# A change to a kernel

A Trainium2 kernel in raw Bass. Each change is traced through the code before it is run; then its result is given, and at the end why.

## The inputs

From the reference program:

~~~python
D_MODEL = 1024
BATCH = 1
SEQ = 512
DEPTH = 2
GRID_W = 64
CTX_LEN = 256
HEAD_DIM = 64
N_GROUPS = 4
MIX_WIDTH = D_MODEL
GROUP_WIDTH = MIX_WIDTH // N_GROUPS
GROUP_HEADS = GROUP_WIDTH // HEAD_DIM
Q_BLOCK = 128
ROPE_THETA = 10000.0
NORM_EPS = 1e-6
NEG_INF = -1e30
GQA_KV_HEADS = 2
MLA_Q_RANK = D_MODEL // 4
MLA_KV_RANK = D_MODEL // 8
MLA_NOPE_DIM = 64
MLA_ROPE_DIM = 32
MLA_V_DIM = GROUP_WIDTH // GROUP_HEADS
RWKV_DECAY_LORA = 64
RWKV_ICLR_LORA = 64
RWKV_GATE_LORA = 160
RWKV_GN_EPS = 64e-5
SWA_KV_HEADS = 2
WINDOW = 128
D_FF = 4 * D_MODEL
A_COLS = GROUP_WIDTH + 2 * GQA_KV_HEADS * HEAD_DIM
B_COLS = MLA_Q_RANK + MLA_KV_RANK + MLA_ROPE_DIM
C_COLS = 3 * GROUP_WIDTH + RWKV_DECAY_LORA + RWKV_ICLR_LORA + RWKV_GATE_LORA
D_COLS = GROUP_WIDTH + 2 * SWA_KV_HEADS * HEAD_DIM
IN_COLS = A_COLS + B_COLS + C_COLS + D_COLS
IN_CUTS = (A_COLS, A_COLS + B_COLS, A_COLS + B_COLS + C_COLS)
kernel_name = 'hybrid_parallel_group_flow_block'
~~~

The reference program's inputs, by name, type and shape:

~~~text
x: float32 [1, 512, 1024]
c: float32 [1, 1024]
ctx: float32 [1, 256, 1024]
c_ctx: float32 [1024]
w_mod: float32 [2, 1024, 6144]
b_mod: float32 [2, 6144]
g_pre_mix: float32 [2, 1024]
g_post_mix: float32 [2, 1024]
g_pre_mlp: float32 [2, 1024]
g_post_mlp: float32 [2, 1024]
w_in: float32 [2, 1024, 2496]
gqa_q_norm: float32 [2, 64]
gqa_k_norm: float32 [2, 64]
mla_q_norm: float32 [2, 256]
mla_kv_norm: float32 [2, 128]
mla_w_uq: float32 [2, 256, 384]
mla_w_ukv: float32 [2, 128, 512]
rwkv_mu: float32 [2, 1056]
rwkv_w0: float32 [2, 2, 256]
rwkv_w2: float32 [2, 2, 64, 256]
rwkv_a0: float32 [2, 2, 256]
rwkv_a2: float32 [2, 2, 64, 256]
rwkv_k_k: float32 [2, 2, 256]
rwkv_k_a: float32 [2, 2, 256]
rwkv_r_k: float32 [2, 4, 64]
rwkv_g2: float32 [2, 160, 256]
rwkv_ln_w: float32 [2, 256]
rwkv_ln_b: float32 [2, 256]
swa_sink: float32 [2, 4]
w_out: float32 [2, 1024, 1024]
w_mlp1: float32 [2, 1024, 4096]
w_mlp2: float32 [2, 4096, 1024]
~~~

## The kernel

This version passes the check below. Parts that the changes do not touch are left out, as marked.

~~~python
from contextlib import ExitStack
import concourse.bass as bass
from concourse import mybir
import numpy as np
ALU = mybir.AluOpType
ACT = mybir.ActivationFunctionType
AX = mybir.AxisListType
F32 = mybir.dt.float32
BF16 = mybir.dt.bfloat16
F32R = mybir.dt.float32r
ds = bass.ds
P = 128
DM = 1024
KT = DM // P
LAT = 512
CTX = 256
TOK = LAT + CTX
NBL, NBC = LAT // P, CTX // P
NB = NBL + NBC
DEPTH = 2
NZ = 20
NMOD = 48
SLOTS = 4
SLAB = 1024
FFG = 4
F_IN = NMOD // SLOTS
F_OUT = F_IN + NZ // SLOTS
F_MLP = F_OUT + KT // SLOTS
FILLS = F_MLP + 2 * FFG * KT // SLOTS
T_OUT = NZ // SLOTS
T_MLP = T_OUT + KT // SLOTS
TILES = T_MLP + 2 * FFG * KT // SLOTS
EPS = 1e-6
GN_EPS = 64e-5
DECAY = 0.6065306597126334
CH = 64
LEVELS = (2, 4, 8, 16, 32)
NEG = -1e30
A_Q, A_K, A_V, D_Q, D_K, D_V, C_Q, C_KV = 0, 2, 3, 4, 6, 7, 8, 10
R_R, R_K, R_V, R_WA, R_GL, R_MISC = 11, 13, 15, 17, 18, 19
PC = {}
# ... lines 42 to 47 left out
NPC = _at
K_ID, K_ONES, K_BD, K_ROT64, K_ROT96 = range(5)
NKF = 5
MASKS_DIR = 2 + 2 + len(LEVELS)
NKM = 2 * MASKS_DIR
W_QB, W_KB, W_VB, W_VA, W_VD = 0, 3072, 6144, 7680, 8448
W_ROPE, W_WMASK, W_UQ, W_UKV = 9472, 11520, 13056, 13824
W_P, W_PT, W_QT = 14336, 15872, 17408
W_U, W_KD, W_G, W_LN = 0, 0, 3072, 17920
W_SCR, SCR = 4608, 6144
W_W2A2, W_G2A, W_G2B, W_SMASK, W_SG, W_A, W_RN = 6400, 7424, 7680, 7936, 8704, 11776, 14848
W_ST = W_SCR + 2 * SCR
WORK = 18432
W_HI, W_LO, W_SPLIT = 0, KT * TOK, 14336
def backbone(nc, xT_d, cT_d, pcol_d, constf_d, constm_d, rope_d, wmask_d, wmod_d, win_d, wout_d, w1_d, w2_d,
             uq_d, ukv_d, w2a2_d, g2_d, ln_d, smask_d, out_d):
    with ExitStack() as ctx:
        place = {}
        def sb(name, cols, dt=F32):
            place[name] = nc.sbuf_base
            return ctx.enter_context(nc.sbuf_tensor(name, [P, cols], dt))
        def sem(name):
            return ctx.enter_context(nc.semaphore(name))
        xT = sb("xT", KT * TOK)
        hT = sb("hT", KT * TOK)
        zT = sb("zT", NZ * TOK)
# ... lines 74 to 86 left out
        ps = ctx.enter_context(nc.psum_tensor("ps", [P, 4096], F32))
        xv = xT[:, :].rearrange("p (k t) -> p k t", k=KT)
# ... lines 89 to 91 left out
        gv = gain[:, :].rearrange("p (n k s) -> p n k s", n=4, s=2)
# ... lines 93 to 96 left out
        def wv(at, *dims):
            n = int(np.prod(dims))
            if len(dims) == 1:
                return work[:, at:at + n]
            if len(dims) == 2:
                return work[:, at:at + n].rearrange("p (a b) -> p a b", a=dims[0])
            return work[:, at:at + n].rearrange("p (a b c) -> p a b c", a=dims[0], b=dims[1])
# ... lines 104 to 110 left out
        qa, qd = (zT[:, t * TOK:t * TOK + 4 * P].rearrange("p (h t) -> p h t", h=4) for t in (C_Q, C_Q + 1))
# ... lines 112 to 114 left out
        def parts(name, over, at, cols):
            return nc.alloc_sbuf_tensor_at(name, [P, cols], F32R, offset=place[over] + 4 * at)
# ... lines 117 to 126 left out
        h1 = zv[:, 2 * KT:2 * KT + 2, :]
        yT = zv[:, 0:KT, :]
        sq = zv[:, KT:2 * KT, :]
        NS, RS = 3400, 2560
        rs = ps[:, RS:RS + TOK]
        rcol = small[:, 80:80 + NB]
        AS, ASPREAD = 2900, (1024, 2048, 0, 3072, 1024)
        KS, BONUS = 3844, 3900
# ... lines 135 to 143 left out
        G = []
# ... lines 145 to 161 left out
        def mask(g, k, n=1):
            o = (g * MASKS_DIR + k) * P
            return km[:, o:o + n * P]
# ... lines 165 to 168 left out
        s_slab = [sem(f"s_slab{q}") for q in range(SLOTS)]
        s_used = [sem(f"s_used{q}") for q in range(SLOTS)]
        s_tile = [sem(f"s_tile{q}") for q in range(SLOTS)]
# ... lines 172 to 176 left out
        s_sq = sem("s_sq")
        s_ssq = sem("s_ssq")
        s_acc = sem("s_acc")
# ... lines 180 to 185 left out
        s_xup = sem("s_xup")
        s_ev = sem("s_ev")
        s_ev2 = sem("s_ev2")
        s_h1 = sem("s_h1")
        s_dve = sem("s_dve")
        s_pool = sem("s_pool")
        s_atab = sem("s_atab")
# ... lines 193 to 196 left out
        s_psp = sem("s_psp")
        s_pn = sem("s_pn")
        s_pair = sem("s_pair")
        s_paire = sem("s_paire")
# ... lines 201 to 206 left out
        s_qz = sem("s_qz")
# ... lines 208 to 234 left out
        def pair(name):
            return [sem(f"{name}{g}") for g in range(2)]
# ... lines 237 to 249 left out
        s_out = sem("s_out")
        def streams(l):
            return ((NBL, 0), (NBC, NBL)) if l < DEPTH - 1 else ((NBL, 0),)
        SQ = 3 * KT
        SCAN = ((NBC, NBL), (NBL, 0))
        def segs(l, mixed):
            if l == DEPTH - 1 and mixed:
                return ((0, 0, LAT),)
            return ((0, 0, LAT), (1, LAT, TOK))
        class Chain:
            def __init__(self, eng, s):
                self.eng, self.s, self.n, self.i, self.per, self.mark = eng, s, 0, None, 0, 0
            def link(self, ins):
                ins.then_inc(self.s, 1)
                self.n += 1
                if self.i is None:
                    self.eng.wait_ge(self.s, self.n)
                else:
                    self.eng.wait_ge(self.s, self.i * self.per + self.n)
            def enter(self, i, per):
                self.i, self.per, self.mark = i, per, self.n
            def leave(self, trips):
                assert self.n - self.mark == self.per, (self.n - self.mark, self.per)
                self.n = self.mark + trips * self.per
                self.i = None
        ROPES = [("kr", R_MISC)] + [(64, tile) for tile in (A_Q, A_Q + 1, A_K, D_Q, D_Q + 1, D_K)] + [("q", h) for h in range(4)]
        HEADS = [(h, h // 2, slice(64 * (h % 2), 64 * (h % 2) + 64)) for h in range(4)]
        def own_half(o, half):
            return ps[:, o:o + 512].rearrange("p (f c) -> p f c", f=2)[:, :, half * 192:half * 192 + 64]
        block = ctx.enter_context(nc.Block())
        @block.sync
        def _(sp):
            sp.dma_start(cT[:, :], cT_d).then_inc(s_const, 16)
            sp.dma_start(pcol[:, :].rearrange("p (l n) -> p l n", l=DEPTH),
                         pcol_d.rearrange("l p n -> p l n")).then_inc(s_const, 16)
            sp.dma_start(kf[:, :], constf_d).then_inc(s_const, 16)
            used = [0]
            def stream(src, first, n):
                with sp.Fori(0, n // SLOTS) as i:
                    for q in range(SLOTS):
                        sp.wait_ge(s_used[q], 1 + used[0] + i)
                        sp.dma_start(slab[:, q * SLAB:(q + 1) * SLAB],
                                     src[ds(first + i * SLOTS + q, 1), :, :].rearrange("a p n -> (a p) n")
                                     ).then_inc(s_slab[q], 16)
                used[0] += n // SLOTS
            for l in range(DEPTH):
                stream(wmod_d, l * NMOD, NMOD // 4)
                if l == 0:
                    for k in range(KT):
                        sp.dma_start(xv[:, k, :], xT_d[:, k, :]).then_inc(s_x, 16)
                stream(wmod_d, l * NMOD + NMOD // 4, 3 * NMOD // 4)
                if l == 0:
                    sp.dma_start(zT[:, 0:NKM * P], constm_d).then_inc(s_maskraw, 16)
                stream(win_d, l * NZ, NZ)
                stream(wout_d, l * KT, KT)
                with sp.Fori(0, FFG) as i:
                    for half, src in ((0, w1_d), (1, w2_d)):
                        for k in range(KT):
                            q = k % SLOTS
                            sp.wait_ge(s_used[q], 1 + i * 4 + (used[0] + 2 * half + k // SLOTS))
                            sp.dma_start(slab[:, q * SLAB:(q + 1) * SLAB],
                                         src[ds(i * KT + (l * FFG * KT + k), 1), :, :].rearrange("a p n -> (a p) n")
                                         ).then_inc(s_slab[q], 16)
                used[0] += 4 * FFG
            sp.wait_ge(s_xup, DEPTH * 2 * KT)
            sp.dma_start(out_d, xv[:, :, 0:LAT]).then_inc(s_out, 16)
            sp.wait_ge(s_out, 16)
        @block.gpsimd
        def _(pool):
            ch = Chain(pool, s_pool)
            for first in (s_S, s_ev, s_ev2, s_modrow, s_P, s_pta, s_ptd, s_on, s_h1, *s_used, *s_tile, *s_y, *s_kv, *s_Sn, *s_AR, *s_BK,
                          *s_ye, *s_Us):
                pool.sem_inc(first, 1)
            def split(q, fill, tile, hi_done=None):
                src = slab[:, q * SLAB:(q + 1) * SLAB]
                if hi_done is None:
                    pool.wait_ge(s_slab[q], (fill + 1) * 16)
                    pool.wait_ge(s_tile[(q - 2) % SLOTS], tile + (2 if q >= 2 else 1))
                    pool.sem_inc(s_sawslab, 1)
                    ch.link(pool.tensor_copy(whi[q % 2], src))
                else:
                    pool.wait_ge(s_whi, hi_done)
                pool.tensor_tensor(wlo[q % 2], src, whi[q % 2], ALU.subtract).then_inc(s_used[q], 1)
            def splits(n, per, fill, tile, hi=None):
                with pool.Fori(0, n) as i:
                    ch.enter(i, per * SLOTS if hi is None else per * SLOTS // 2)
                    for j in range(per):
                        for q in range(SLOTS):
                            k = j * SLOTS + q - KT
                            done = None if hi is None or k < 0 else i * KT + (hi + k + 1)
                            split(q, i * per + (fill + j), i * per + (tile + j), done)
                    ch.leave(n)
            for l in range(DEPTH):
                pool.wait_ge(s_modT, l + 1)
                for dst, src in ((rope, rope_d), (wmask, wmask_d), (uq, uq_d[l]), (ukv, ukv_d[l])):
                    pool.dma_start(dst, src).then_inc(s_atab, 16)
                pool.memset(vD[:, 0, :], 0.0)
                pool.memset(vD[:, 5, :], 0.0).then_inc(s_pads, 1)
                splits(NZ // SLOTS, 1, FILLS * l + F_IN, TILES * l)
                pool.wait_ge(s_pair, 12 * l + 2)
                pool.memset(zv[:, D_V, 0:P], 0.0)
                pool.memset(zv[:, D_V, P + LAT:TOK], 0.0).then_inc(s_pads, 1)
                pool.wait_ge(s_pair, 12 * (l + 1))
                pool.wait_ge(s_roped, 11 * l + 7)
                pool.wait_ge(s_pads, 2 * (l + 1))
                nbs = zv[:, A_V, :]
                for i in range(NBL):
                    pool.wait_ge(s_S, 1 + (l * NB + i) * 12)
                    pool.tensor_copy(kwin, zv[:, D_V, i * P:i * P + 384]).then_inc(s_kw, 1)
                    for k in range(9)[i * 3:i * 3 + 3]:
                        z = zv[:, R_R + k, :]
                        ch.link(pool.tensor_tensor(nbs[:, 1:TOK - 1], z[:, 0:TOK - 2], z[:, 2:TOK], ALU.add))
                        pool.tensor_copy(nbs[:, 0:1], z[:, 1:2])
                        pool.tensor_copy(nbs[:, TOK - 1:TOK], z[:, TOK - 2:TOK - 1])
# ... lines 364 to 366 left out
                        ch.link(pool.tensor_tensor(nbs, nbs, omm[:, 9 + k:10 + k].to_broadcast([P, TOK]), ALU.mult))
                        ch.link(pool.tensor_tensor(z, z, nbs, ALU.add))
                pool.sem_inc(s_shift, 1)
                pool.wait_ge(s_on, 1 + 12 * (l * NB + (NB if l == 0 else NBL)))
# ... lines 371 to 377 left out
                for f in range(2):
                    ch.link(pool.tensor_tensor(bonus_in[:, f, :], kd[:, f, :], kd[:, 2 + f, :], ALU.add))
                    pool.tensor_tensor(bonus_in[:, f, :], bonus_in[:, f, :], zv[:, R_R + f, :],
                                       ALU.mult).then_inc(s_bonin, 1)
                pool.wait_ge(s_prep, 5 * l + 5)
                step0 = NB * l
                for n, b0 in SCAN:
                    with pool.Fori(0, n) as i:
                        ch.enter(i, 2)
                        for g in range(2):
                            r = G[g]
# ... lines 389 to 391 left out
                            pool.wait_ge(s_y[g], 1 + i + step0)
                            pool.tensor_tensor(r["bt"], bh[:, 2 * g:2 * g + 2, ds(off, P)], r["ei"], ALU.mult)
                            pool.tensor_tensor(r["kt"], kd[:, 2 * g:2 * g + 2, ds(off, P)], r["ei"],
                                               ALU.mult).then_inc(s_BK[g], 1)
                            pool.tensor_copy(r["vs"], zT[:, ds(vof + 8 * TOK, 256)]).then_inc(s_V[g], 1)
                        for g in range(2):
                            r = G[g]
                            pool.wait_ge(s_msk[g], (i + step0) * 3 + 1)
                            pool.wait_ge(s_kv[g], 1 + (i + step0) * 2)
                            ch.link(pool.tensor_tensor(
                                r["tt"], r["abr"][:, :, 0:P],
                                mask(g, 3).unsqueeze(1).to_broadcast([P, 4, P]), ALU.mult))
                            pool.tensor_tensor(r["tt"], r["tt"], ident.unsqueeze(1).to_broadcast([P, 4, P]),
                                               ALU.add).then_inc(s_tti[g], 1)
                        ch.leave(n)
                    step0 = step0 + n
                pool.wait_ge(s_rout, 2 * (l + 1))
                splits(KT // SLOTS, 1, FILLS * l + F_OUT, TILES * l + T_OUT)
                splits(FFG, 4, FILLS * l + F_MLP, TILES * l + T_MLP, FFG * KT * l)
                t = TOK if l < DEPTH - 1 else LAT
                for k in range(1, KT):
                    pool.wait_ge(s_sq, SQ * l + 2 * KT + k + 1)
                    ins = pool.tensor_tensor(sq[:, 0, 0:t], sq[:, 0, 0:t], sq[:, k, 0:t], ALU.add)
                    if k < KT - 1:
                        ch.link(ins)
                ins.then_inc(s_acc, 1)
        @block.scalar
        def _(act):
            nc_ = nc.scalar
            def par(l, name, k=0):
                return pcol[:, l * NPC + PC[name] + k:l * NPC + PC[name] + k + 1]
            act.wait_ge(s_const, 48)
            nc_.activation(silu[:, :], cT[:, :], ACT.Sigmoid).then_inc(s_silu, 1)
            def squares(l, which, src):
                t = TOK if l < DEPTH - 1 else LAT
                for k in range(KT):
                    if which == 2:
                        act.wait_ge(s_xup, 16 * l + k + 1)
                    else:
                        act.wait_ge(s_ev2, 1 + 32 * l + 24 + k + 1)
                    nc_.activation(sq[:, k, 0:t], src[:, k, 0:t], ACT.Square).then_inc(s_sq, 1)
            def root(n, nb):
                act.wait_ge(s_ssq, n + 1)
                nc_.activation(rcol[:, 0:nb], ps[:, NS:NS + nb], ACT.Sqrt, scale=1.0 / DM,
                               bias=eps[:, 0:1]).then_inc(s_rt, 1)
            def first_parts(l, which):
                for k in range(KT):
                    act.wait_ge(s_xn, 16 * l + 4 * which + k + 1)
                    if which == 0:
                        ins = nc_.activation(pre_hi[0][:, k, :], hv[:, k, :], ACT.Copy)
                    else:
                        for s, a, b in segs(l, True):
                            ins = nc_.activation(pre_hi[2][:, k, a:b], hv[:, k, a:b], ACT.Identity,
                                                 bias=mv[:, 24 + k, s:s + 1])
                    ins.then_inc(s_h, 1)
            for l in range(DEPTH):
                def modulation(first):
                    with act.Fori(0, 6) as i:
                        act.wait_ge(s_used[3], 1 + i + (FILLS * l + first + 1))
                        nc_.activation(work[0:2, ds(i * 512 + first * 512, 512)], ps[0:2, 3584:4096],
                                       ACT.Copy).then_inc(s_modrow, 1)
# ... lines 453 to 457 left out
                with act.Fori(0, NZ // SLOTS) as i:
                    for q in range(SLOTS):
                        act.wait_ge(s_tile[q], 1 + i + (TILES * l + 1))
                        nc_.activation(zT[:, ds(i * (SLOTS * TOK) + q * TOK, TOK)],
                                       ps[:, (q % 2) * 1024:(q % 2) * 1024 + TOK], ACT.Copy).then_inc(s_ev, 1)
                act.wait_ge(s_ev, 1 + 60 * l + NZ)
                for n, tile in enumerate((A_Q, A_Q + 1, A_K, C_Q, C_Q + 1, C_KV)):
                    nc_.activation(work[:, n * TOK:(n + 1) * TOK], zv[:, tile, :], ACT.Square).then_inc(s_psq, 1)
# ... lines 466 to 469 left out
                for n in range(12):
# ... lines 471 to 483 left out
                    else:
                        ins = nc_.activation(wv(W_VB + 1024, 512), ps[:, o:o + 512], ACT.Copy)
                    ins.then_inc(s_paire, 1)
                act.wait_ge(s_roped, 11 * l + 1)
                nc_.activation(kB[64:96], zv[64:96, R_MISC, :].unsqueeze(1).to_broadcast([32, 4, TOK]),
# ... lines 489 to 502 left out
                        def exps(h):
                            act.wait_ge(s_nm, it * 12 + (h + 1))
                            masked = h >= 8 and b0 == 0
                            w = 640 if masked else nk * P
                            if h >= 2:
                                act.wait_ge(s_T, it * 12 + (h - 1))
                            src = prob[:, h % 2, 0:w] if masked else ps[:, (h % 2) * 1024:(h % 2) * 1024 + w]
                            nc_.activation(prob[:, h % 2, 0:w], src, ACT.Exp, bias=small[:, h:h + 1],
                                           accum_out=small[:, 16 + h:17 + h]).then_inc(s_P, 1)
                            if h >= 8:
                                nc_.activation(small[:, 32 + h:33 + h], par(l, "sink", h - 8), ACT.Exp,
                                               bias=small[:, h:h + 1]).then_inc(s_es, 1)
                        def turned(h):
                            act.wait_ge(s_T, it * 12 + (h + 1))
                            if h >= 2:
                                act.wait_ge(s_O, it * 12 + (h - 1))
                            w = LAT if nk == NB else P
                            nc_.activation(probT[:, h % 2, 0:w], ps[:, 2048:2048 + w], ACT.Copy).then_inc(s_pta, 1)
# ... lines 521 to 560 left out
                for n, b0 in SCAN:
# ... lines 562 to 615 left out
                    step0 = step0 + n
                nbk = NB if l < DEPTH - 1 else NBL
                act.wait_ge(s_rout, 2 * l + 1)
                nc_.activation(small[:, 48:48 + 4 * nbk], small[:, 48:48 + 4 * nbk], ACT.Sqrt).then_inc(s_rt, 1)
                for f in range(KT):
                    act.wait_ge(s_ot, KT * l + f + 1)
                    t = nbk * P
                    nc_.activation(o_hi[:, f, 0:t], ps[:, (f % 2) * 1024:(f % 2) * 1024 + t], ACT.Copy).then_inc(s_ote, 1)
                t = TOK if l < DEPTH - 1 else LAT
                with act.Fori(0, KT // SLOTS) as i:
                    for q in range(SLOTS):
                        act.wait_ge(s_tile[q], 1 + i + (TILES * l + T_OUT + 1))
                        src = ps[:, (q % 2) * 1024:(q % 2) * 1024 + t]
                        nc_.activation(zT[:, ds(i * (SLOTS * TOK) + q * TOK, t)], src, ACT.Copy)
                        nc_.activation(zT[:, ds(i * (SLOTS * TOK) + (KT + q) * TOK, t)], src, ACT.Square).then_inc(s_ev, 1)
                root(4 * l + 1, nbk)
                squares(l, 2, xv)
                root(4 * l + 2, nbk)
                first_parts(l, 2)
                with act.Fori(0, FFG) as i:
                    def second_weights(k):
                        q = k % SLOTS
                        act.wait_ge(s_slab[q], i * 64 + 16 * (FILLS * l + F_MLP + 2 + k // SLOTS + 1))
                        act.wait_ge(s_tile[(q - 2) % SLOTS], 1 + i * 4 + (TILES * l + T_MLP + 2 + (k - 2) // SLOTS + 1))
                        nc_.activation(whi[q % 2], slab[:, q * SLAB:(q + 1) * SLAB], ACT.Copy).then_inc(s_whi, 1)
                    for k in range(KT):
                        if k >= KT - 2:
                            second_weights(k - (KT - 2))
                        act.wait_ge(s_tile[k % SLOTS], 1 + i * 4 + (TILES * l + T_MLP + k // SLOTS + 1))
                        act.wait_ge(s_h1, 1 + i * KT + (32 * l + (k - 1 if k >= 2 else 0)))
                        nc_.activation(h1[:, k % 2, 0:t], ps[:, (k % 2) * 1024:(k % 2) * 1024 + t],
                                       ACT.Relu).then_inc(s_ev, 1)
                    for k in range(2, KT):
                        second_weights(k)
                squares(l, 3, yT)
                root(4 * l + 3, nbk)
        @block.vector
        def _(dve):
            ch = Chain(dve, s_dve)
            V = nc.vector
            def pars(l, name, n, k=0):
                return pcol[:, l * NPC + PC[name] + k:l * NPC + PC[name] + k + n]
            V.memset(eps[:, :], EPS).then_inc(s_gain, 1)
            dve.wait_ge(s_silu, 1)
            V.tensor_tensor(silu[:, :], silu[:, :], cT[:, :], ALU.mult).then_inc(s_silu, 1)
            def gn_roots(n):
                return n // 4 + (1 if n % 4 else 0)
            def add_square(l, which, k, t):
                if which == 1:
                    dve.wait_ge(s_ev, 1 + 60 * l + NZ + k + 1)
                else:
                    dve.wait_ge(s_sq, SQ * l + (which // 2) * KT + k + 1)
                ins = V.tensor_tensor(sq[:, 0, 0:t], sq[:, 0, 0:t], sq[:, k, 0:t], ALU.add)
                if k < KT - 1:
                    ch.link(ins)
                else:
                    ins.then_inc(s_acc, 1)
            def squares(l):
                for k in range(KT):
                    V.tensor_tensor(sq[:, k, :], xv[:, k, :], xv[:, k, :], ALU.mult).then_inc(s_sq, 1)
                for k in range(1, KT):
                    add_square(l, 0, k, TOK)
            def inverse_root(n, t):
                dve.wait_ge(s_rt, n + 1 + gn_roots(n))
                V.reciprocal(rcol[:, 0:t // P], rcol[:, 0:t // P]).then_inc(s_rec, 1)
                dve.wait_ge(s_rs, n + 1)
            def before_mixer(l):
                for k in range(KT + 1):
                    if k < KT:
                        for s, a, b in segs(l, False):
                            ins = V.tensor_scalar(hv[:, k, a:b], hv[:, k, a:b], gv[:, 0, k, s:s + 1], mv[:, k, s:s + 1],
                                                  ALU.mult, ALU.add)
                        ins.then_inc(s_xn, 1)
                    if k:
                        dve.wait_ge(s_h, 16 * l + k)
                        V.tensor_tensor(pre_lo[:, k - 1, :], hv[:, k - 1, :], pre_hi[0][:, k - 1, :],
                                        ALU.subtract).then_inc(s_hlo, 1)
            def before_mlp(l):
                inverse_root(4 * l + 2, TOK if l < DEPTH - 1 else LAT)
                for k in range(KT + 1):
                    if k < KT:
                        for s, a, b in segs(l, True):
                            ins = V.scalar_tensor_tensor(out=hv[:, k, a:b], in0=xv[:, k, a:b], scalar=gv[:, 2, k, s:s + 1],
                                                         in1=rs[:, a:b], op0=ALU.mult, op1=ALU.mult)
                        ins.then_inc(s_xn, 1)
                    if k:
                        dve.wait_ge(s_h, 16 * l + 8 + k)
                        for s, a, b in segs(l, True):
                            ins = V.scalar_tensor_tensor(out=pre_lo[:, k - 1, a:b], in0=hv[:, k - 1, a:b],
                                                         scalar=mv[:, 23 + k, s:s + 1], in1=pre_hi[2][:, k - 1, a:b],
                                                         op0=ALU.add, op1=ALU.subtract)
                        ins.then_inc(s_hlo, 1)
            def post(l, which):
                t = TOK if l < DEPTH - 1 else LAT
                inverse_root(4 * l + which, t)
                for k in range(KT + 2):
                    if k < KT:
                        ch.link(V.tensor_tensor(yT[:, k, 0:t], yT[:, k, 0:t], rs[:, 0:t], ALU.mult))
                        for s, a, b in segs(l, True):
                            ins = V.scalar_tensor_tensor(out=xv[:, k, a:b], in0=yT[:, k, a:b],
                                                         scalar=gv[:, which, k, s:s + 1],
                                                         in1=xv[:, k, a:b], op0=ALU.mult, op1=ALU.add)
                        ins.then_inc(s_xup, 1)
                    if k >= 3:
                        if which == 1:
                            add_square(l, 2, k - 2, t)
            for l in range(DEPTH):
                if l == 0:
                    dve.wait_ge(s_x, 16 * KT)
                else:
                    dve.wait_ge(s_xup, 16 * l)
                squares(l)
                inverse_root(4 * l, TOK)
                for k in range(KT):
                    ins = V.tensor_tensor(hv[:, k, :], xv[:, k, :], rs, ALU.mult)
                ch.link(ins)
                if l == 0:
                    dve.wait_ge(s_maskraw, 16)
                    V.tensor_copy(km[:, :], zT[:, 0:NKM * P]).then_inc(s_masks, 1)
                dve.wait_ge(s_modps, l + 1)
                if l:
                    dve.wait_ge(s_h, 16)
                ch.link(V.tensor_tensor(mv, ps[:, 3584:3584 + 2 * NMOD].rearrange("p (k s) -> p k s", s=2),
                                        pars(l, "b_mod", NMOD).unsqueeze(2).to_broadcast([P, NMOD, 2]), ALU.add))
                for n, (name, part, plus) in enumerate((("g_pre_mix", 8, 1), ("g_post_mix", 16, 0),
                                                        ("g_pre_mlp", 32, 1), ("g_post_mlp", 40, 0))):
                    if plus:
                        ch.link(V.tensor_scalar(gv[:, n], mv[:, part:part + 8, :], 1.0, None, ALU.add))
                    V.tensor_tensor(gv[:, n], gv[:, n] if plus else mv[:, part:part + 8, :],
                                    pars(l, name, 8).unsqueeze(2).to_broadcast([P, 8, 2]), ALU.mult)
                V.tensor_scalar(omm[:, 0:9], pars(l, "mu", 9), -1.0, 1.0, ALU.mult, ALU.add)
                V.tensor_scalar(omm[:, 9:18], pars(l, "mu", 9), 0.5, None, ALU.mult)
                V.tensor_scalar(omm[:, 18:22], pars(l, "k_a", 4), -1.0, 1.0, ALU.mult, ALU.add)
                ch.link(V.tensor_scalar(omm[:, 22:26], pars(l, "sink", 4), -1.0, None, ALU.mult))
                dve.sem_inc(s_modT, 1)
                before_mixer(l)
                for n, (tile, name) in enumerate(((A_Q, "q_norm"), (A_Q + 1, "q_norm"), (A_K, "k_norm"),
                                                  (C_Q, "cq_norm"), (C_KV, "ckv_norm"))):
                    if n == 0:
                        dve.wait_ge(s_prt, l + 1)
                        V.reciprocal(small[:, 0:48], small[:, 0:48]).then_inc(s_prec, 1)
                    dve.wait_ge(s_psp, 5 * l + n + 1)
                    r = ps[:, ASPREAD[n]:ASPREAD[n] + TOK]
                    for j in range(2 if tile == C_Q else 1):
                        V.scalar_tensor_tensor(out=zv[:, tile + j, :], in0=zv[:, tile + j, :], scalar=pars(l, name, 1, j),
                                               in1=r, op0=ALU.mult, op1=ALU.mult).then_inc(s_pn, 1)
                dve.wait_ge(s_atab, 64 * (l + 1))
                for n, (where, tile) in enumerate(ROPES):
                    p = 96 if where != 64 else P
                    tab = 2 if where != 64 else 0
                    x = qB[0:p, tile, 0:LAT] if where == "q" else zv[0:p, tile, 0:LAT]
                    dst = zv[:, D_V, P:P + LAT] if tile == D_K and where == 64 else x
                    o = 1024 + (n % 4) * 512
                    tmp = work[0:p, W_PT + (n % 2) * LAT:W_PT + (n % 2) * LAT + LAT]
                    dve.wait_ge(s_rot, 11 * l + n + 1)
                    V.tensor_tensor(tmp, ps[0:p, o:o + LAT], rope[0:p, tab + 1, :], ALU.mult)
                    ch.link(V.tensor_tensor(x, x, rope[0:p, tab, :], ALU.mult))
                    if tile == D_K and where == 64:
                        dve.wait_ge(s_pair, 12 * l + 2)
                    V.tensor_tensor(dst, x, tmp, ALU.add).then_inc(s_roped, 1)
                dve.wait_ge(s_paire, 12 * (l + 1))
                for q in (qa, qd):
                    for g in range(2):
                        ins = V.memset(q[64 - 64 * g:128 - 64 * g, 2 * g:2 * g + 2, :], 0.0)
                ins.then_inc(s_qz, 1)
                for n, b0 in streams(l):
                    nk = NB if b0 == 0 else NBC
                    win = b0 == 0
                    with dve.Fori(0, n) as i:
                        it = i + (l * NB + b0)
                        ch.enter(i, (8 if win else 4) + 12 + 4)
                        def peak(h):
                            dve.wait_ge(s_S, 1 + it * 12 + (h + 1))
                            o = (h % 2) * 1024
                            src = ps[:, o:o + nk * P]
                            if h >= 8 and win:
                                dve.wait_ge(s_T, it * 12 + (h - 1))
                                V.tensor_tensor(prob[:, h % 2, 0:384], ps[:, o:o + 384],
                                                work[:, ds(i * 384 + W_WMASK, 384)], ALU.add)
                                ch.link(V.tensor_copy(prob[:, h % 2, 384:640], ps[:, o + 512:o + TOK]))
                                src = prob[:, h % 2, 0:640]
                            nm = small[:, h:h + 1]
                            ins = V.tensor_reduce(nm, src, AX.X, ALU.max, negate=True)
                            if h >= 8:
                                ch.link(ins)
# ... lines 801 to 803 left out
                        def turned(h):
                            dve.wait_ge(s_T, it * 12 + (h + 1))
                            if h >= 2:
                                dve.wait_ge(s_O, it * 12 + (h - 1))
                            a = LAT if win else P
                            n_ = P if h >= 8 or not win else CTX
                            V.tensor_copy(probT[:, h % 2, a:a + n_], ps[:, 2560:2560 + n_]).then_inc(s_ptd, 1)
                        def normed(h):
                            sm = small[:, 16 + h:17 + h]
                            dve.wait_ge(s_P, 1 + it * 12 + (h + 1))
                            if h >= 8:
                                dve.wait_ge(s_es, it * 4 + (h - 7))
                                ch.link(V.tensor_tensor(sm, sm, small[:, 32 + h:33 + h], ALU.add))
                            ch.link(V.reciprocal(sm, sm))
                            dve.wait_ge(s_O, it * 12 + (h + 1))
# ... lines 819 to 875 left out
                for n, b0 in SCAN:
                    with dve.Fori(0, n) as i:
# ... lines 878 to 900 left out
                        for g in range(2):
# ... lines 902 to 905 left out
                            V.tensor_tensor(r["t"], r["t"], ident.unsqueeze(1).to_broadcast([P, 4, P]),
                                            ALU.add).then_inc(s_msk[g], 1)
                        for j in range(len(LEVELS)):
                            for g in range(2):
# ... lines 910 to 913 left out
                            for g in range(2):
# ... lines 915 to 917 left out
                                V.tensor_tensor(x, x, ps[:, o:o + 512].rearrange("p (h t) -> p h t", h=4),
                                                ALU.add).then_inc(s_Tu[g], 1)
                        for k in range(2):
                            for g in range(2):
# ... lines 922 to 927 left out
                                V.tensor_tensor(r["u"][rows], ps[rows, g * 2048 + 512:g * 2048 + 1024].rearrange(
                                    "p (h s i) -> p h s i", h=4, s=2)[:, :, k, :], r["uv"][rows],
                                    ALU.add).then_inc(s_Us[g], 1)
                            for g in range(2):
                                r = G[g]
# ... lines 933 to 962 left out
                ch.link(V.tensor_reduce(var, t4, AX.X, ALU.add))
                V.tensor_scalar(var, var, 1.0 / 64, GN_EPS, ALU.mult, ALU.add).then_inc(s_rout, 1)
                dve.wait_ge(s_bon, l + 1)
                ch.link(V.tensor_tensor(v4, v4, bon[:, 0:4 * nbk].rearrange("p (b h) -> p b h", h=4).unsqueeze(3)
# ... lines 967 to 988 left out
                with dve.Fori(0, FFG) as i:
                    ch.enter(i, 2 * KT)
                    for k in range(KT):
                        dve.wait_ge(s_ev, 1 + i * KT + (60 * l + NZ + KT + k + 1))
                        raw = h1[:, k % 2, 0:t]
                        ch.link(V.tensor_tensor(raw, raw, raw, ALU.mult))
                        ch.link(V.tensor_copy(h1_hi[:, k, 0:t], raw))
                        V.tensor_tensor(h1_lo[:, k, 0:t], raw, h1_hi[:, k, 0:t], ALU.subtract).then_inc(s_h1, 1)
                    dve.wait_ge(s_ev2, 1 + i * KT + 32 * l)
                    for k in range(KT):
                        dve.wait_ge(s_tile[k % SLOTS], 1 + i * 4 + (TILES * l + T_MLP + 2 + k // SLOTS + 1))
                        o = 2048 + (k % 2) * 1024
                        V.tensor_tensor(yT[:, k, 0:t], yT[:, k, 0:t], ps[:, o:o + t], ALU.add).then_inc(s_ev2, 1)
                    ch.leave(FFG)
                dve.wait_ge(s_ev2, 1 + 32 * (l + 1))
                post(l, 3)
        @block.tensor
        def _(pe):
            def mm(out, lhsT, rhs, start=True, stop=True):
                return pe.matmul(out, lhsT, rhs, start=start, stop=stop)
            fills = [0]
            def product(hi, lo, o, q, fill, t, ready=None):
                pe.wait_ge(s_used[q], fill + 2)
                for a, b in ((0, LAT), (LAT, TOK)) if t == TOK else ((0, LAT),):
                    out = ps[:, o + a:o + b]
                    for k in range(KT):
                        if ready is not None and a == 0:
                            pe.wait_ge(ready[0], ready[1] + k)
                        w1, w2 = (w[q % 2][:, k * P:(k + 1) * P] for w in (whi, wlo))
                        mm(out, w1, hi[:, k, a:b], k == 0, False)
                        mm(out, w1, lo[:, k, a:b], False, False)
                        ins = mm(out, w2, hi[:, k, a:b], False, k == KT - 1)
                return ins
            def ssq(l, which):
                n = 4 * l + which
                nb = NB if which == 0 or l < DEPTH - 1 else NBL
                pe.wait_ge(s_acc, n + 1)
                for b in range(nb):
                    ins = mm(ps[:, NS + b:NS + b + 1], sq[:, 0, b * P:(b + 1) * P], ones[:, 0:1])
                ins.then_inc(s_ssq, 1)
                pe.wait_ge(s_rec, n + 1)
                for b in range(nb):
                    ins = mm(ps[:, RS + b * P:RS + (b + 1) * P], rcol[:, b:b + 1].to_broadcast([P, P]), ident)
                ins.then_inc(s_rs, 1)
            def keep_clock(o, n):
                for _ in range(n):
                    mm(ps[:, o:o + 512], ident, kf[:, 0:512])
            def spread_heads(o, col):
                for j in range(2):
                    ins = mm(ps[64 * j:64 * j + 64, o:o + P], small[:, col + j:col + j + 1].to_broadcast([P, 64]), ident)
                return ins
            pe.wait_ge(s_silu, 2)
            pe.wait_ge(s_const, 48)
            for l in range(DEPTH):
                t = TOK if l < DEPTH - 1 else LAT
                nbk = t // P
                def modulation(first):
                    with pe.Fori(0, 6) as i:
                        pe.wait_ge(s_modrow, 1 + i + (12 * l + first))
                        for q in range(SLOTS):
                            pe.wait_ge(s_slab[q], i * 16 + 16 * (fills[0] + 1))
                            for j in range(2):
                                k = 2 * q + j
                                ins = mm(ps[0:2, 3584:4096], silu[:, 2 * k:2 * k + 2],
                                         slab[:, q * SLAB + j * 512:q * SLAB + (j + 1) * 512], k == 0, k == KT - 1)
                            ins.then_inc(s_used[q], 1)
                    fills[0] += 6
# ... lines 1056 to 1063 left out
                with pe.Fori(0, NZ // SLOTS) as i:
                    for q in range(SLOTS):
                        tile = i * SLOTS + (60 * l + q)
                        if l or q >= 2:
                            pe.wait_ge(s_ev, 1 + tile - 1)
                        else:
                            pe.wait_ge(s_ev, 1 + i * SLOTS)
                        ins = product(pre_hi[0], pre_lo, (q % 2) * 1024, q, i + fills[0], TOK,
                                      (s_hlo, 16 * l + 1) if q == 0 else None)
                        ins.then_inc(s_tile[q], 1)
                fills[0] += NZ // SLOTS
                pe.wait_ge(s_ev, 1 + 60 * l + NZ)
                def turn(n, tile):
                    o = (n % 2) * 3072
                    for b in range(NB):
                        ins = pe.transpose(ps[:, o + b * P:o + (b + 1) * P], zv[:, tile, b * P:(b + 1) * P], ident)
                    ins.then_inc(s_pair, 1)
                def latent(n):
                    pe.wait_ge(s_paire, 12 * l + n - 1)
                    o = (n % 2) * 3072
                    if n < 10:
# ... lines 1085 to 1096 left out
                def rotate(n):
                    where, tile = ROPES[n]
                    o = 1024 + (n % 4) * 512
                    if n >= 4:
                        pe.wait_ge(s_roped, 11 * l + n - 3)
                    if where == 64:
                        ins = mm(ps[:, o:o + LAT], rot64, zv[:, tile, 0:LAT])
                    else:
                        x = qB[0:96, tile, 0:LAT] if where == "q" else zv[0:96, tile, 0:LAT]
                        ins = mm(ps[0:96, o:o + LAT], rot96, x)
                    ins.then_inc(s_rot, 1)
# ... lines 1108 to 1121 left out
                for n, o in enumerate(ASPREAD):
                    if n == 2:
                        pe.wait_ge(s_paire, 12 * l + 1)
                    if n == 3:
                        pe.wait_ge(s_paire, 12 * l + 2)
                    if n == 4:
                        pe.wait_ge(s_pn, 6 * l + 1)
# ... lines 1129 to 1142 left out
                for n in range(7, 11):
                    rotate(n)
                pe.wait_ge(s_paire, 12 * (l + 1))
                keep_clock(0, 7)
                pe.wait_ge(s_roped, 11 * (l + 1))
                pe.wait_ge(s_krc, l + 1)
                pe.wait_ge(s_pads, 2 * (l + 1))
                pe.wait_ge(s_qz, l + 1)
                for n, b0 in streams(l):
                    win = b0 == 0
# ... lines 1153 to 1176 left out
                        def turns(h):
                            pe.wait_ge(s_P, 1 + it * 12 + (h + 1))
                            pe.wait_ge(s_pta, 1 + it * 12 + h)
                            pe.wait_ge(s_ptd, 1 + it * 12 + h)
                            for b in range(5 if win and h >= 8 else nk):
                                c = 2048 + b * (P if win else 512)
                                ins = pe.transpose(ps[:, c:c + P],
                                                   prob[:, h % 2, b * P:(b + 1) * P], ident)
                            ins.then_inc(s_T, 1)
# ... lines 1186 to 1393 left out
                with pe.Fori(0, KT // SLOTS) as i:
                    for q in range(SLOTS):
                        pe.wait_ge(s_ev, 1 + i * SLOTS + (60 * l + NZ + q - 1))
                        product(o_hi, o_lo, (q % 2) * 1024, q, i + fills[0], t).then_inc(s_tile[q], 1)
                fills[0] += KT // SLOTS
                ssq(l, 1)
                keep_clock(0, 22 if l < DEPTH - 1 else 15)
                ssq(l, 2)
                with pe.Fori(0, FFG) as i:
                    for k in range(KT):
                        q = k % SLOTS
                        pe.wait_ge(s_ev, 1 + i * KT + (60 * l + NZ + KT + k - 1))
                        product(pre_hi[2], pre_lo, (k % 2) * 1024, q, i * 4 + (fills[0] + k // SLOTS), t,
                                (s_hlo, 16 * l + 9) if k == 0 else None).then_inc(s_tile[q], 1)
                    for k in range(KT):
                        q = k % SLOTS
# ... lines 1410 to 1413 left out
                        product(h1_hi, h1_lo, 2048 + (k % 2) * 1024, q, i * 4 + (fills[0] + 2 + k // SLOTS), t,
                                (s_h1, i * KT + (32 * l + 2)) if k == 0 else None).then_inc(s_tile[q], 1)
                fills[0] += 4 * FFG
                ssq(l, 3)
# ... lines 1418 to 1426 left out
    def rotation(dim, base, size, matrix, cos, sin):
        n = dim // 4
        for part in range(2):
            ang = place[part][None, :] * inv[dim][:, None]
            for half in range(2):
                at = base + part * 2 * n + half * n
                other = base + part * 2 * n + (1 - half) * n
                cos[at:at + n] = np.cos(ang)
                sin[at:at + n] = np.sin(ang)
                for j in range(n):
                    matrix[other + j, at + j] = -1.0 if half == 0 else 1.0
# ... lines 1438 to 1446 left out
        before = (lambda a, b: a < b) if g == 0 else (lambda a, b: a > b)
# ... lines 1448 to 1463 left out
def kernel(**inputs):
# ... lines 1465 to 1467 left out
    L = DEPTH
    def tiles(v):
        return v.reshape(L, -1, P).transpose(0, 2, 1)
    def slabs(w):
        n = w.shape[2] // P
        return w.reshape(L, KT, P, n, P).transpose(0, 3, 2, 1, 4).reshape(L * n, P, KT * P)
# ... lines 1474 to 1482 left out
    pcol = np.concatenate([
        tiles(a["b_mod"]), tiles(a["g_pre_mix"]), tiles(a["g_post_mix"]), tiles(a["g_pre_mlp"]), tiles(a["g_post_mlp"]),
        tiles(np.tile(a["gqa_q_norm"], (1, 2))), tiles(np.tile(a["gqa_k_norm"], (1, 2))), tiles(a["mla_q_norm"]),
# ... lines 1486 to 1509 left out
    args = [nc.dram_tensor(f"{k}_dram", v.shape, mybir.dt.from_np(v.dtype), kind="ExternalInput").ap() for k, v in data.items()]
    args.append(nc.dram_tensor("out_dram", (P, KT, LAT), F32, kind="ExternalOutput").ap())
# ... lines 1512 to 1516 left out
~~~

## The check

Each version is built for the chip and then run in the instruction-level simulator with its race detector on. The run must end, and the outputs must be finite and agree with the reference within bounds. A version can fail by a data race, a semaphore race, a deadlock, NaN or inf, wrong values, a read of memory that it has not written, or a refusal by the build. The simulator fills memory that was never written with NaN and refuses most reads of bytes that still belong to an earlier tile.

## Change 1, to the kernel above

~~~diff
--- before.py
+++ after.py
@@ -311,9 +311,10 @@
                                          src[ds(i * KT + (l * FFG * KT + k), 1), :, :].rearrange("a p n -> (a p) n")
                                          ).then_inc(s_slab[q], 16)
                 used[0] += 4 * FFG
-            sp.wait_ge(s_xup, DEPTH * 2 * KT)
-            sp.dma_start(out_d, xv[:, :, 0:LAT]).then_inc(s_out, 16)
-            sp.wait_ge(s_out, 16)
+            for k in range(KT):
+                sp.wait_ge(s_xup, DEPTH * 2 * KT - KT + k + 1)
+                sp.dma_start(out_d[:, k, :], xv[:, k, 0:LAT]).then_inc(s_out, 16)
+            sp.wait_ge(s_out, 16 * KT)
         @block.gpsimd
         def _(pool):
             ch = Chain(pool, s_pool)
@@ -332,13 +333,21 @@
                 pool.tensor_tensor(wlo[q % 2], src, whi[q % 2], ALU.subtract).then_inc(s_used[q], 1)
             def splits(n, per, fill, tile, hi=None):
                 with pool.Fori(0, n) as i:
-                    ch.enter(i, per * SLOTS if hi is None else per * SLOTS // 2)
+                    ch.enter(i, per * SLOTS if hi is None else 2)
                     for j in range(per):
                         for q in range(SLOTS):
-                            k = j * SLOTS + q - KT
-                            done = None if hi is None or k < 0 else i * KT + (hi + k + 1)
+                            k = j * SLOTS + q
+                            done = None if hi is None or k < 2 else i * (2 * KT - 2) + (hi + k - 1)
                             split(q, i * per + (fill + j), i * per + (tile + j), done)
                     ch.leave(n)
+            def sum_squares(l, which):
+                t = TOK if l < DEPTH - 1 else LAT
+                for k in range(1, KT):
+                    pool.wait_ge(s_sq, SQ * l + (which - 1) * KT + k + 1)
+                    ins = pool.tensor_tensor(sq[:, 0, 0:t], sq[:, 0, 0:t], sq[:, k, 0:t], ALU.add)
+                    if k < KT - 1:
+                        ch.link(ins)
+                ins.then_inc(s_acc, 1)
             for l in range(DEPTH):
                 pool.wait_ge(s_modT, l + 1)
                 for dst, src in ((rope, rope_d), (wmask, wmask_d), (uq, uq_d[l]), (ukv, ukv_d[l])):
@@ -407,14 +416,9 @@
                     step0 = step0 + n
                 pool.wait_ge(s_rout, 2 * (l + 1))
                 splits(KT // SLOTS, 1, FILLS * l + F_OUT, TILES * l + T_OUT)
-                splits(FFG, 4, FILLS * l + F_MLP, TILES * l + T_MLP, FFG * KT * l)
-                t = TOK if l < DEPTH - 1 else LAT
-                for k in range(1, KT):
-                    pool.wait_ge(s_sq, SQ * l + 2 * KT + k + 1)
-                    ins = pool.tensor_tensor(sq[:, 0, 0:t], sq[:, 0, 0:t], sq[:, k, 0:t], ALU.add)
-                    if k < KT - 1:
-                        ch.link(ins)
-                ins.then_inc(s_acc, 1)
+                sum_squares(l, 2)
+                splits(FFG, 4, FILLS * l + F_MLP, TILES * l + T_MLP, FFG * (2 * KT - 2) * l)
+                sum_squares(l, 3)
         @block.scalar
         def _(act):
             nc_ = nc.scalar
@@ -633,20 +637,16 @@
                 root(4 * l + 2, nbk)
                 first_parts(l, 2)
                 with act.Fori(0, FFG) as i:
-                    def second_weights(k):
-                        q = k % SLOTS
-                        act.wait_ge(s_slab[q], i * 64 + 16 * (FILLS * l + F_MLP + 2 + k // SLOTS + 1))
-                        act.wait_ge(s_tile[(q - 2) % SLOTS], 1 + i * 4 + (TILES * l + T_MLP + 2 + (k - 2) // SLOTS + 1))
+                    for n in range(2, 2 * KT):
+                        q = n % SLOTS
+                        act.wait_ge(s_slab[q], i * 64 + 16 * (FILLS * l + F_MLP + n // SLOTS + 1))
+                        k = n - 2
+                        act.wait_ge(s_tile[k % SLOTS], 1 + i * 4 + (TILES * l + T_MLP + k // SLOTS + 1))
                         nc_.activation(whi[q % 2], slab[:, q * SLAB:(q + 1) * SLAB], ACT.Copy).then_inc(s_whi, 1)
-                    for k in range(KT):
-                        if k >= KT - 2:
-                            second_weights(k - (KT - 2))
-                        act.wait_ge(s_tile[k % SLOTS], 1 + i * 4 + (TILES * l + T_MLP + k // SLOTS + 1))
-                        act.wait_ge(s_h1, 1 + i * KT + (32 * l + (k - 1 if k >= 2 else 0)))
-                        nc_.activation(h1[:, k % 2, 0:t], ps[:, (k % 2) * 1024:(k % 2) * 1024 + t],
-                                       ACT.Relu).then_inc(s_ev, 1)
-                    for k in range(2, KT):
-                        second_weights(k)
+                        if k < KT:
+                            act.wait_ge(s_h1, 1 + i * KT + (32 * l + (k - 1 if k >= 2 else 0)))
+                            nc_.activation(h1[:, k % 2, 0:t], ps[:, (k % 2) * 1024:(k % 2) * 1024 + t],
+                                           ACT.Relu).then_inc(s_ev, 1)
                 squares(l, 3, yT)
                 root(4 * l + 3, nbk)
         @block.vector
@@ -664,7 +664,7 @@
                 if which == 1:
                     dve.wait_ge(s_ev, 1 + 60 * l + NZ + k + 1)
                 else:
-                    dve.wait_ge(s_sq, SQ * l + (which // 2) * KT + k + 1)
+                    dve.wait_ge(s_sq, SQ * l + k + 1)
                 ins = V.tensor_tensor(sq[:, 0, 0:t], sq[:, 0, 0:t], sq[:, k, 0:t], ALU.add)
                 if k < KT - 1:
                     ch.link(ins)
@@ -708,17 +708,13 @@
             def post(l, which):
                 t = TOK if l < DEPTH - 1 else LAT
                 inverse_root(4 * l + which, t)
-                for k in range(KT + 2):
-                    if k < KT:
-                        ch.link(V.tensor_tensor(yT[:, k, 0:t], yT[:, k, 0:t], rs[:, 0:t], ALU.mult))
-                        for s, a, b in segs(l, True):
-                            ins = V.scalar_tensor_tensor(out=xv[:, k, a:b], in0=yT[:, k, a:b],
-                                                         scalar=gv[:, which, k, s:s + 1],
-                                                         in1=xv[:, k, a:b], op0=ALU.mult, op1=ALU.add)
-                        ins.then_inc(s_xup, 1)
-                    if k >= 3:
-                        if which == 1:
-                            add_square(l, 2, k - 2, t)
+                for k in range(KT):
+                    ch.link(V.tensor_tensor(yT[:, k, 0:t], yT[:, k, 0:t], rs[:, 0:t], ALU.mult))
+                    for s, a, b in segs(l, True):
+                        ins = V.scalar_tensor_tensor(out=xv[:, k, a:b], in0=yT[:, k, a:b],
+                                                     scalar=gv[:, which, k, s:s + 1],
+                                                     in1=xv[:, k, a:b], op0=ALU.mult, op1=ALU.add)
+                    ins.then_inc(s_xup, 1)
             for l in range(DEPTH):
                 if l == 0:
                     dve.wait_ge(s_x, 16 * KT)
@@ -761,6 +757,12 @@
                                                in1=r, op0=ALU.mult, op1=ALU.mult).then_inc(s_pn, 1)
                 dve.wait_ge(s_atab, 64 * (l + 1))
                 for n, (where, tile) in enumerate(ROPES):
+                    if n == 7:
+                        dve.wait_ge(s_paire, 12 * l + 6)
+                    for q in (qa, qd):
+                        for g in range(2):
+                            ins = V.memset(q[64 - 64 * g:128 - 64 * g, 2 * g:2 * g + 2, :], 0.0)
+                    ins.then_inc(s_qz, 1)
                     p = 96 if where != 64 else P
                     tab = 2 if where != 64 else 0
                     x = qB[0:p, tile, 0:LAT] if where == "q" else zv[0:p, tile, 0:LAT]
@@ -774,10 +776,6 @@
                         dve.wait_ge(s_pair, 12 * l + 2)
                     V.tensor_tensor(dst, x, tmp, ALU.add).then_inc(s_roped, 1)
                 dve.wait_ge(s_paire, 12 * (l + 1))
-                for q in (qa, qd):
-                    for g in range(2):
-                        ins = V.memset(q[64 - 64 * g:128 - 64 * g, 2 * g:2 * g + 2, :], 0.0)
-                ins.then_inc(s_qz, 1)
                 for n, b0 in streams(l):
                     nk = NB if b0 == 0 else NBC
                     win = b0 == 0
~~~

### Trace

1. The hunks, in order.
 - Sync engine: the single output DMA becomes eight, one per `k`; touches `s_xup`, `s_out`, `xv`, `out_d`.
 - Pool `splits`: Pool makes `whi` only for slots 0 and 1 of an MLP trip; chain count 2; new `s_whi` thresholds.
 - Pool `sum_squares`: sums 2 and 3 on Pool; touches `sq`, `s_sq`, `s_acc`.
 - Scalar MLP loop: one loop `n` = 2..15 makes `whi` and, for `k = n - 2 < 8`, does the Relu into `h1`; touches `s_whi`, `s_ev`, `whi`, PSUM at 0 and 1024.
 - Vector `add_square`: the threshold loses its `which` term.
 - Vector `post`: the sum for `which == 1` is dropped.
 - Vector rope loop: a wait for `n == 7`, plus the memsets of `qa`, `qd` with `s_qz`.
 - Vector, before attention: the old memsets after `s_paire` 12(l+1) go.

2. Output DMAs. `s_xup` gains 8 in each `post`, so 16 per layer and 32 in all. The thresholds are 32 - 8 + k + 1, that is 25 for `k` = 0 and 32 for `k` = 7. In the last `post`, increment 25 follows the write of `xv[:, 0]`, and later increments follow in order on the same engine. Each slice is [128, 512] on both sides. The eight DMAs add 128 to `s_out`, and the only wait is for `16 * KT` = 128, the full total, so sharing a semaphore is harmless here. This closes.

3. Does Pool's `s_whi` count match? Scalar increments 14 times per trip (n = 2..15). Pool waits for `i * 14 + (hi + k - 1)` with `hi = 56 * l`: trip 0, k = 2 needs 1; k = 15 needs 14; trip 3, k = 15 needs 56; layer 1, trip 0, k = 2 needs 57. These are the matching copies. The chain has two links per trip (k = 0, 1), and `ch.enter(i, 2)` agrees with the assertion in `leave`.

4. Is `whi[q % 2]` overwritten too early? Scalar at n waits for the tile of slot n - 2: n = 2 needs `s_tile[0]` at 1 + 4i + TILES·l + T_MLP + 1, which is product 0 of that trip. That product had waited `s_used`, which Pool increments after its subtraction, so both readers of the old `whi` are done. Pool at k = 0 waits `s_tile[2]` at tile + 1, which covers slot 14 of the previous trip, and at k = 1 `s_tile[3]`, covering slot 15. The same product completions free `wlo`. The added lines close the reuse.

5. Can the merged Scalar loop deadlock? At n = 2 Scalar makes slot 2 after product 0, then Relu 0 after the same product. Product 2 needs `whi` 2 and the Relu of 0, both finished at that step. At n = 9 it makes slot 9 after product 7, then Relu 7, waiting for `s_h1` 1 + 8i + 32l + 6, which Vector reaches from Relu 5. At n = 10 it waits for product 8, whose last operand needs Relu 7 already issued at n = 9. At n = 15 it waits for product 13. No cycle. `s_ev` still gains 8 per trip. `s_sawslab` is incremented less often now; no printed line waits on it, and left-out lines cannot be judged.

6. Sums on Pool. `s_sq` grows by 8 in each of Vector squares 0, Scalar squares 2 and Scalar squares 3, so SQ = 24. For `which = 2` the threshold is 24l + 8 + k + 1, and for 3 it is 24l + 16 + k + 1. Both are correct, and k = 1 covers `sq[:, 0]` too, as one engine increments in order. Each add is linked with a wait before the next. `s_acc` still gains four per layer, in order: sum 2 follows `s_xup`, hence follows sum 1 and its use by `ssq`. Sum 2 stands before the MLP splits on Pool, and its inputs need only `post(l, 1)`, so no cycle. Add-square 0 uses 24l + k + 1, the same value as before.

7. Now the rope loop. The indentation matters: only `dve.wait_ge(s_paire, 12 * l + 6)` belongs to `if n == 7`. The lines `for q in (qa, qd):` and `ins.then_inc(s_qz, 1)` are at loop level, so they run for every n from 0 to 10. At n = 0 the printed waits ahead are `s_psp` at 5l + 5 and `s_atab`. No wait on `s_paire` has been made at that point in the layer.

8. Which bytes are those? `qa` is columns 0 to 511 of tile C_Q = 8 and `qd` those of tile 9. The memsets zero partitions 64-127 of heads 0, 1 and partitions 0-63 of heads 2, 3, half of each. Tiles 8 and 9 also hold the latent query, which Vector has just normalised under `"cq_norm"`, raising `s_pn` to 6l + 5. The consumer is the up-projection through `uq` to `qB`, made by TensorE in `latent`, whose body is partly left out. The removed code held the memset until `s_paire` 12(l+1), when all twelve pairs were evacuated, and the new `12 * l + 6` marks where the latent query was taken to be consumed.

9. Could those TensorE reads nevertheless precede the n = 0 memset? `latent(n)` waits `s_paire` at 12l + n - 1 and pairs 0 and 1 are the turns, so latent work starts at n = 2. It needs the normalised C_Q, available only from `s_pn` 6l + 5, which Vector raises just before the C_KV step and the memset. Vector needs only `s_psp` 5l + 5 from TensorE, which the spread of n = 4 gives before the latent matmuls can all have been evacuated. Nothing printed in that stretch makes Vector wait for a read of C_Q. The wait on `s_pn` holds TensorE neither behind nor ahead of a memset that follows it. So nothing printed there orders Vector's write after TensorE's read of the same bytes; the Trainium skill's architecture page says engines synchronise only through semaphores.

10. What follows from it: the memset probably lands before the matmuls, so half of the latent query would read as zero, giving wrong `qB`. Also `s_qz` now gains 11 per layer, while TensorE waits for `l + 1`; at layer 1 the value 2 was already passed in layer 0, so that wait no longer guards the zeros. Both are later consequences of the same hunk.

11. Forecast. The MLP reordering, sums and output hunks close. The memsets for n = 0..6 write tiles C_Q and C_Q + 1 with no wait on their TensorE readers, on every schedule, in the first layer. The race detector should report that first, ahead of the wrong values and of the loosened `s_qz`. The remaining doubt lies in the left-out `latent` lines.

Verdict before the run: it fails with a data race (chance of passing: 3 in 100).

### Result

The version failed with a data race.

~~~text
RaceCondition: Single-core race (core 0)
WRITE(zT) without proper synchronization with prior op WRITE(zT) which is DVE instruction #67, but this WRITE is only synchronized with DVE instructions through #64.
Prior Instruction I-3714 : DVE TensorScalarPtr wait:S[s_psp]>=4 out=[dt.float32@zT_set+6144:[[15360, 128], [1, 768]]] in=[dt.float32@zT_set+6144:[[15360, 128], [1, 768]], dt.float32@pcol_set+82:[[232, 128], [1, 1]], dt.float32@ps_set+3072:[[4096, 128], [1, 768]]] op0=AluOpType.mult reverse0=False op1=AluOpType.mult reverse1=False apply_transpose=False is_tensor_scalar_addr=False is_scalar_tensor_tensor=True is_tensor_tensor_scan=False negate_second_output=False  update:S[s_pn]++1
Current Instruction I-3719 : DVE Memset wait:S[s_atab]>=64 out=[dt.float32@zT_set+989184:[[15360, 64], [1, 256]]] mode=Const constant=0 
~~~

## Trying a fix

Step 7 found it: the memsets sit outside `if n == 7`. Step 9 named TensorE's read; the message names Vector's own "cq_norm" write, `s_psp` 4, at 6144, column 0 of C_Q. The memset's 989184 is 64 * 15360 + 6144. They belong behind the `s_paire` wait, once per layer.

~~~diff
--- before.py
+++ after.py
@@ -760,8 +760,8 @@
                     if n == 7:
                         dve.wait_ge(s_paire, 12 * l + 6)
-                    for q in (qa, qd):
-                        for g in range(2):
-                            ins = V.memset(q[64 - 64 * g:128 - 64 * g, 2 * g:2 * g + 2, :], 0.0)
-                    ins.then_inc(s_qz, 1)
+                        for q in (qa, qd):
+                            for g in range(2):
+                                ins = V.memset(q[64 - 64 * g:128 - 64 * g, 2 * g:2 * g + 2, :], 0.0)
+                        ins.then_inc(s_qz, 1)
                     p = 96 if where != 64 else P
                     tab = 2 if where != 64 else 0
~~~

The memsets run once per layer, behind six evacuated pairs. Pairs 2 to 5 are likely the four `qB` heads, whose matmuls wait for both C_Q tiles, so the wait would order the norm's writes and TensorE's reads. `s_qz` again gains one per layer, matching `l + 1`. The remaining risks are a different pair order in the left-out part of `latent`, and a left-out wait on `s_sawslab`, which now counts fewer increments. Both seem unlikely. Chance of passing: 85 in 100.

The patched version passed the check.

The pass confirms that no race is reported once the memsets stand under `if n == 7`; the patched version was not run on a chip. The patch cures the reported pair and gives up nothing of the change: the zeros still come before the last four ropes. For that pair the order rests on printed lines: the `ch.link` waits of ropes 0 to 6 now stand between the norm and the memsets. That `s_paire` at 12l + 6 covers TensorE's reads of C_Q rests partly on left-out lines, as the forecast's "likely" admits. No run tested the other hunks alone.

## Why change 1 failed

The rule, from the message, is that program order alone does not order two Vector writes of the same bytes: a completion wait or an explicit drain has to stand between them. Before the change, the `ch.link` waits of the rope loop and the `s_paire` wait at 12(l+1) stood between the norm and the memsets.

On a chip harm is likely (not run): nothing printed keeps TensorE's later read of the latent query from seeing zeros. For the Vector write pair alone harm is less clear; the Trainium skill's page "VectorE: DVE Perf Modes" reports stale same-engine reads where no semaphore stands between.

The trace in hindsight. The forecast of a data race was right, with the faulty lines found but another pair named. Step 7 decided it. Step 11 is false in "The race detector should report that first", meaning TensorE's readers: the message names two Vector writes. Step 9 missed that pair, though step 8 had said that Vector had just normalised the tile. The TensorE pair remains likely, and rests on the partly left-out `latent`. Step 10's 11 increments of `s_qz` per layer against `l + 1` are real in the code, and the patched version increments once per layer. Step 10 leaves out that TensorE also waits for `s_roped` at 11(l+1), whose last increment comes after the last memset in Vector's order, so the idle `s_qz` wait is not shown to be a race of its own. Its "half of the latent query" is too much: the memsets clear half of the first 512 columns of each tile, and the norm wrote 768, so it is a third.

To carry over. When a block moves into a loop beside a new conditional wait, check by indentation which trips run it without the wait, and check its writes against unwaited earlier writes on the same engine as well as against other engines' reads.
